# A change to a kernel

A Trainium2 kernel in Tile. Each change is traced through the code before it is run; then its result is given, and at the end why.

## The inputs

From the reference program:

~~~python
D_MODEL = 1024
BATCH = 1
SEQ = 512
DEPTH = 1
DEC_BATCH = 8
DEC_SEQ = 1
PAST_LEN = 1024
PAGE_SIZE = 128
D_MIX = D_MODEL
D_A = D_MIX // 2
D_B = D_MIX - D_A
H_A = 4
DV_A = D_A // H_A
DK_A = DV_A // 2
GATE_RANK = 16
GATE_TEMP = 16.0
GLA_CHUNK = 64
H_B = 8
HD_B = D_B // H_B
DILATED_GROUPS = ((128, 1), (512, 4), (2048, 16))
WINDOW = 2048
ATTN_BLOCK = 128
N_BUCKETS = 32
MAX_EXACT = 16
MAX_DISTANCE = 2048
LN_EPS = 1e-5
RMS_EPS = 1e-6
DEEPNORM_ALPHA = (2.0 * DEPTH) ** 0.25
DEEPNORM_BETA = (8.0 * DEPTH) ** -0.25
SPLITS = (H_A * DK_A, H_A * DK_A, D_A, GATE_RANK, D_A, D_B, D_B, D_B, D_B)
D_IN = 256 + 256 + 512 + 16 + 512 + 512 + 512 + 512 + 512
kernel_name = "hymba_gla_dilated_swa_deepnorm_step"
F32 = jnp.float32
_drawn_inputs = setup_inputs
def setup_inputs(seed: int = 0) -> dict:
    key = jax.random.key(seed)
    ks = jax.random.split(key, 14)
    w_past = min(WINDOW, PAST_LEN)
    x_prompt = jax.random.normal(ks[0], (BATCH, SEQ, D_MODEL), F32)
    x_sample = jax.random.normal(ks[1], (DEC_BATCH, DEC_SEQ, D_MODEL), F32)
    state_gla = 0.5 * jax.random.normal(ks[2], (DEPTH, DEC_BATCH, H_A, DK_A, DV_A), F32)
    cache_k_win = jax.random.normal(ks[3], (DEPTH, DEC_BATCH, w_past, H_B, HD_B), F32)
    cache_v_win = jax.random.normal(ks[4], (DEPTH, DEC_BATCH, w_past, H_B, HD_B), F32)
    col_scale = np.ones((D_IN,), np.float32)
    offs = np.cumsum((0,) + SPLITS)
    col_scale[offs[2]:offs[3]] = DEEPNORM_BETA
    col_scale[offs[7]:offs[8]] = DEEPNORM_BETA
    w_in = jax.random.normal(ks[5], (DEPTH, D_MODEL, D_IN), F32) * (D_MODEL ** -0.5) * jnp.asarray(col_scale)
    w_alpha2 = jax.random.normal(ks[6], (DEPTH, GATE_RANK, H_A * DK_A), F32) * (GATE_RANK ** -0.5)
    b_alpha = 0.1 * jax.random.normal(ks[7], (DEPTH, H_A * DK_A), F32)
    gla_norm_g = 1.0 + 0.02 * jax.random.normal(ks[8], (DEPTH, DV_A), F32)
    w_out = jax.random.normal(ks[9], (DEPTH, D_MIX, D_MODEL), F32) * (D_MIX ** -0.5) * DEEPNORM_BETA
    ln_g = 1.0 + 0.02 * jax.random.normal(ks[10], (DEPTH, D_MODEL), F32)
    ln_b = 0.02 * jax.random.normal(ks[11], (DEPTH, D_MODEL), F32)
    rel_bias = 0.5 * jax.random.normal(ks[12], (N_BUCKETS, H_B), F32)
    return {"x_prompt": x_prompt, "x_sample": x_sample, "state_gla": state_gla,
            "cache_k_win": cache_k_win, "cache_v_win": cache_v_win,
            "w_in": w_in, "w_alpha2": w_alpha2, "b_alpha": b_alpha, "gla_norm_g": gla_norm_g,
            "w_out": w_out, "ln_g": ln_g, "ln_b": ln_b, "rel_bias": rel_bias}
def setup_inputs(seed=0):
    import zlib
    import numpy as np
    out = dict(_drawn_inputs(seed))
    spreads = {}
    factors = {'cache_k_win': 3.086, 'gla_norm_g': 8.0, 'ln_g': 2.857, 'ln_b': 2.83, 'rel_bias': 5.071}
    for name, (base, spread) in spreads.items():
        noise = np.random.default_rng([zlib.crc32(name.encode()), seed]).standard_normal(out[name].shape)
        drawn = base * np.exp(spread * noise) if base else spread * noise
        out[name] = __import__('jax').numpy.asarray(drawn.astype(out[name].dtype))
    for name, factor in factors.items():
        out[name] = (out[name] * factor).astype(out[name].dtype)
    return out
~~~

## The kernel

This version passes the check below. Parts that the changes do not touch are left out, as marked.

~~~python
import math
from collections import defaultdict
from contextlib import ExitStack
import numpy as np
import concourse.bass as bass
import concourse.tile as tile
from concourse import mybir
from concourse._compat import with_exitstack
F32 = mybir.dt.float32
F32R = mybir.dt.float32r
I32 = mybir.dt.int32
BF16 = mybir.dt.bfloat16
U8 = mybir.dt.uint8
AF = mybir.ActivationFunctionType
ALU = mybir.AluOpType
AX = mybir.AxisListType
P = 128
DM = 1024
KT = DM // P
NP = 512
NB = 8
NT = NP + NB
TW = (NP // 2 + NB, NP // 2)
TS = (slice(0, TW[0]), slice(TW[0], NT))
TT = NP // P
Q0, QN = (0, P, TW[0], TW[0] + P), (P, P + NB, P, P)
HA, HB = 4, 8
GW = 256
ALPHA = 2.0 ** 0.25
LN_EPS = 1e-5
RMS_EPS = 1e-6
LEVELS = (32, 16, 8, 4, 2, 1)
CH = 64
NC = NP // CH
NEG = -1.0e30
OFF = dict(qa=0, ka=256, va=512, za=1024, ga=1040, qb=1552, kb=2064, vb=2576, gb=3088)
D_IN = 3600
C_ID = 0
C_ONE = 128
C_BLK = 129
C_E2 = 131
C_PN = 259
C_LN = 291
C_AV = 355
C_SG = 419
C_MB = 547
C_W = 675
C_M = len(LEVELS) * 32 + CH
T_N = 512
T_P = 768
T_R = 35
T_D = T_N + 128
T_W = T_D + 258
N_WARM = 7
ROWS = 66
SLOTS = dict(
    g=23,
    w=8, r=3,
    sv=4,
    pt=2, far=5, tp=2, vp=2,
    t2=2, st=3,
    pr=4,
    t1=5, ob=3,
    m=6)
BANKS = dict(d=3, s=3, t=2)
FROM_POOL = 2500.0
TO_PE, FROM_PE, OTHER, AFTER_DMA, WITHIN = 600.0, 250.0, 150.0, 500.0, 120.0
LATE = 1000.0
SWITCH = 140
RING = 8
PIECE = 256
SPARE = 800.0
ORDER = "qa0 qb0 qb1 qb2 qb3 kb0 kb1 vb0 kb2 kb3 gb0 vb1 gb1 gb2 va0 gb3 va1 ga0 ga1 ga2 ga3".split()
class Op:
    made = 0
    def __init__(self, eng, fn, args, kw):
        self.eng, self.fn, self.args, self.kw = eng, fn, args, kw
        Op.made += 1
        aps = [x for x in args if isinstance(x, bass.AP)]
        extra = [x for x in kw.values() if isinstance(x, bass.AP)]
        self.writes, self.reads = [aps[0]], aps[1:] + [x for k, x in kw.items() if isinstance(x, bass.AP) and k != "accum_out"]
        if "accum_out" in kw:
            self.writes.append(kw["accum_out"])
        if fn == "tensor_tensor_reduce":
            self.writes.append(self.reads.pop())
        n = max(size(x) for x in aps + extra)
        psum = any(x.tensor.space == bass.MemoryType.PSUM for x in aps)
        self.mode = None
        self.port = eng.name == "POOL" or (eng.name == "DVE" and len(aps) + len(extra) > 1 and not psum and n > 64)
        if fn == "dma_start":
            c = 640 if eng.name == "SP" else 100
            x = aps[aps[0].tensor.space == bass.MemoryType.DRAM]
            run = 4 * min(run_of(x) for x in aps)
            rate = 130 if run <= 128 else 175 if x.ap[0][1] <= 64 else 340 if run >= 4096 else 230
            self.xfer = max(4 * total(x) / rate, 200)
            self.late = 600 * (rate == 175)
        elif eng.name == "PE":
            m, n, slow = size(aps[1]), size(aps[2]), aps[2].dtype == F32
            self.mode = tuple(32 if x <= 32 else 64 if x <= 64 else P for x in (aps[1].ap[0][1], m if slow and fn != "transpose" else P))
            r0 = aps[1].offset // aps[1].ap[0][0] // 32
            c0 = aps[0].offset // aps[0].ap[0][0] // 32 if self.mode[1] < P else 0
            self.cells = [(r, k) for r in range(r0, r0 + self.mode[0] // 32) for k in range(c0, c0 + self.mode[1] // 32)]
            self.gap = 17 if slow and fn != "transpose" else 5
            if fn == "transpose":
                c = 109
            else:
                c = 2 * max(n * .8333 + 2, m * .83 + 5) if slow else max(n, 64) * .4167 + 11
        elif eng.name == "DVE":
            fast = fn in ("tensor_copy", "tensor_scalar", "memset") and not psum
            ptr = fn in ("tensor_scalar", "scalar_tensor_tensor") and any(size(x) == 1 for x in aps[1:]) and n > 1
            c = ((n / 2 if fast else n) + (155 if fn == "transpose" else 124 if ptr else 66)) / .96
        elif eng.name == "ACT":
            c = n / 1.2 + (52 if psum else 97) + 90 * (len(extra) + (fn == "mul" and len(aps) > 2))
        else:
            c = n * .87 if fn == "memset" else n * 2.15 + 100
        self.cost = c
def run_of(x):
    n = 1
    for step, c in reversed(x.ap[1:]):
        if step != n:
            break
        n *= c
    return n
def size(x):
    return math.prod(c for _, c in x.ap[1:])
def total(x):
    return math.prod(c for _, c in x.ap)
class Engine:
    def __init__(self, name, eng):
        self.name, self.eng, self.free = name, eng, 0.0
        self.port_from = self.port_to = self.last = 0.0
        self.mode, self.cells = None, {}
    def __getattr__(self, fn):
        return lambda *args, **kw: Op(self, fn, args, kw)
class Need:
    def __init__(self, tag, name, shape, dt=F32, spare=0):
        self.tags, self.name, self.shape, self.dt, self.spare = (tag,) if isinstance(tag, str) else tag, name, shape, dt, spare
class Pair:
    def __init__(self, *needs):
        self.needs = needs
class Batch(list):
    eng, mode, cells, port, gap = (property(lambda self, n=n: getattr(self[0], n)) for n in ("eng", "mode", "cells", "port", "gap"))
    cost = property(lambda self: sum(x.cost for x in self))
class At:
    def __init__(self, name, n=1):
        self.name, self.n = name, n
class Task:
    def __init__(self, gen, prio, seq):
        self.gen, self.prio, self.seq = gen, prio, seq
        self.item = self.heads = None
        self.done = False
class Plan:
    def __init__(self, nc):
        self.engines = {n: Engine(n, e) for n, e in (("PE", nc.tensor), ("DVE", nc.vector), ("ACT", nc.scalar),
                                                     ("POOL", nc.gpsimd), ("SP", nc.sync))}
        self.dma = 0.0
        self.ring = [0.0] * RING
        self.tasks, self.marks = [], defaultdict(int)
        self.slots, self.slot_of, self.uses, self.shares = {}, {}, defaultdict(dict), {}
        self.seq = self.issued = 0
    def pool(self, tag, n, pool):
        self.slots[tag] = [(pool, f"{tag}{i}", {}) for i in range(n)]
    def add(self, gen, prio):
        self.seq += 1
        self.tasks.append(Task(gen, prio, self.seq))
    def mark(self, name):
        self.marks[name] += 1
    def share(self, x, n):
        self.shares[x.tensor.name] = n
    def free(self, *xs):
        for x in xs:
            name = x.tensor.name
            self.shares[name] = self.shares.get(name, 1) - 1
            if self.shares[name] == 0:
                last = {}
                for (_, eng), end in self.uses.pop(name, {}).items():
                    last[eng] = max(last.get(eng, 0.0), end)
                tag, (pool, t, _) = self.slot_of.pop(name)
                self.slots[tag].append((pool, t, last))
    def alloc(self, need):
        for i, tag in enumerate(need.tags):
            slots = self.slots[tag]
            if len(slots) > (need.spare if i == len(need.tags) - 1 else 0):
                s = min(slots, key=lambda s: max(s[2].values(), default=0.0))
                slots.remove(s)
                pool, t, last = s
                x = pool.tile(need.shape, need.dt, name=need.name, tag=t)
                self.slot_of[x.tensor.name] = (tag, s)
                whole = (True, 0, P, 0, 1 << 30)
                self.uses[x.tensor.name] = {(whole, e): end for e, end in last.items()}
                return x
        return None
    @staticmethod
    def region(x, write):
        if x.tensor.space == bass.MemoryType.DRAM:
            return (write, 0, 1, 0, 1)
        step, n = x.ap[0]
        b = 1 if x.dtype == U8 else 2 if x.dtype == BF16 else 4
        pitch = math.prod(x.tensor.shape[1:])
        k = step // pitch if b == 4 and step % pitch == 0 else 1
        p, f = divmod(x.offset, step // k)
        return (write, p, p + (n - 1) * k + 1, f * b, (f + 1 + sum((c - 1) * s for s, c in x.ap[1:])) * b)
    def ready(self, op):
        t = 0.0
        for write, aps in ((False, op.reads), (True, op.writes)):
            for x in aps:
                _, p0, p1, f0, f1 = self.region(x, write)
                bank = x.tensor.space == bass.MemoryType.PSUM
                for ((w, q0, q1, g0, g1), e), end in self.uses[x.tensor.name].items():
                    same = e == op.eng.name
                    if w and write and x.tensor.space == bass.MemoryType.DRAM:
                        continue
                    if not same and bank or (w if same else w or write) and p0 < q1 and q0 < p1 and f0 < g1 and g0 < f1:
                        if same:
                            lat = WITHIN if e in ("DVE", "ACT") else 0.0
                        else:
                            lat = AFTER_DMA if e == "SP" else FROM_POOL if e == "POOL" else TO_PE if op.eng.name == "PE" else FROM_PE if e == "PE" else OTHER
                        t = max(t, end + lat)
        return t
    def advance(self, t):
# ... lines 221 to 223 left out
        while True:
# ... lines 225 to 243 left out
            if isinstance(t.item, Batch):
                t.heads, t.item = [(t.item, max(self.ready(op) for op in t.item))], None
                return True
            if isinstance(t.item, (Op, tuple)):
# ... lines 248 to 250 left out
                return True
    def run(self):
        while self.tasks:
            best = None
# ... lines 255 to 269 left out
            t = best[1]
            op, ready = min(t.heads, key=lambda h: self.begin(*h) + h[0].cost)
            t.heads = None
            for op in op if isinstance(op, Batch) else (op,):
                self.issue(op, self.begin(op, ready))
    def begin(self, op, ready):
        eng = op.eng
        if op.mode:
            if op.mode == eng.mode:
                return max(ready, eng.last + op.gap, *(eng.cells.get(x, 0.0) for x in op.cells))
            return max(ready, eng.free)
        start = max(eng.free, ready, self.ring[0] if op.fn == "dma_start" else 0.0)
        if op.port:
            other = self.engines["DVE" if eng.name == "POOL" else "POOL"]
            if other.port_from <= start < other.port_to:
                start = other.port_to
        return start
    def issue(self, op, start):
        eng = op.eng
        end = start + op.cost
        if op.mode:
            if op.mode != eng.mode:
                end += max(0.0, eng.free + SWITCH - start)
                eng.mode, eng.cells = op.mode, {}
            eng.last = start
            eng.cells.update((x, end) for x in op.cells)
        eng.free = max(eng.free, end)
        if op.port:
            eng.port_from, eng.port_to = start, end
        unit = "SP" if op.fn == "dma_start" else eng.name
        if unit == "SP":
            end = 300 + LATE * (self.dma > start + 1300) + op.late
            self.dma = max(self.dma, start + 1300) + op.xfer * (1.0 if start < 2700 else .8 if start < 9000 else 1)
            end += self.dma
            self.ring = self.ring[1:] + [end]
        for write, aps in ((False, op.reads), (True, op.writes)):
            for x in aps:
                self.uses[x.tensor.name][self.region(x, write), unit] = end
        getattr(eng.eng, op.fn)(*op.args, **op.kw)
        self.issued += 1
@with_exitstack
def trunk(ctx: ExitStack, tc: tile.TileContext, xT, xp, xs, state, ck, cv, w_in, wab, gnorm,
# ... lines 312 to 314 left out
    PS = bass.MemoryType.PSUM
    Op.made = 0
    plan = Plan(nc)
    T, V, S, G, D = (plan.engines[n] for n in ("PE", "DVE", "ACT", "POOL", "SP"))
    const = ctx.enter_context(tc.tile_pool(name="const", bufs=1))
    buf = ctx.enter_context(tc.tile_pool(name="buf", bufs=1))
    acc = ctx.enter_context(tc.tile_pool(name="acc", bufs=1, space=PS))
    dram = ctx.enter_context(tc.tile_pool(name="dram", bufs=1, space=bass.MemoryType.DRAM))
# ... lines 323 to 327 left out
    def bank(tag, name):
        return Need(tag, name, [P, 512])
    def cst(name, shape, dt=F32):
        return const.tile(shape, dt, name=name)
    def rsqrt(o, x, scale, eps, between=None):
        n = size(x)
        t = yield Need("m", "newton", [P, 2 * n])
        t, half = t[:x.ap[0][1], :n], t[:x.ap[0][1], n:]
        if between:
            yield S.activation(o, x, AF.Ln, scale=scale, bias=ln_eps)
# ... lines 338 to 352 left out
    def copy(o, x):
        return V.tensor_copy(o, x), S.copy(o, x)
    def split(raw, hi, lo):
        yield S.copy(hi, raw)
        yield V.tensor_tensor(lo, raw, hi.bitcast(F32), op=ALU.subtract)
    cf = cst("cf", [P, C_E2])
    ident = cf[:, C_ID:C_ID + P]
    one = cf[:, C_ONE:C_ONE + 1]
    blk = cf[:, C_BLK:C_BLK + 2]
    cm_w = cst("cm", [P, C_M // 4], I32)
    cm = cm_w.bitcast(U8)[:, :len(LEVELS) * 32].rearrange("p (l t) -> p l t", t=32)
    cm_d = cm_w.bitcast(U8)[:, len(LEVELS) * 32:]
    gn = cst("gn", [P, 1])
    keep = cst("keep", [P, P])
    same = cst("same", [P, P])
    rb_w = cst("rb", [ROWS, ROWS], F32R)
    rb = rb_w[:, :64].rearrange("p (b h) -> p b h", b=NB)
    ka_s, qa_s = cst("ka_s", [P, 2, NB]), cst("qa_s", [P, 2, NB])
    la_s = cst("la_s", [P, 2, NB])
    dg = cst("dg", [P, TT * HA])
    el = cst("el", [P, 2, NC])
    ssq, rmss = cst("ssq", [P, TT * HA]), cst("rmss", [P, TT * HA])
    q_s, k_s = cst("q_s", [P, 4, NB]), cst("k_s", [P, 4, NB])
    q_rows = cst("q_rows", [32, P])
    vnt, vat = cst("vnt", [P, 4, NB]), cst("vat", [P, 4, NB])
    lt_w = cst("lt", [P, 130])
    lt = lt_w[:, :P].rearrange("p (k r) -> p k r", k=2)
    sums_s, pn_r = cst("sums_s", [ROWS, 2]), cst("pn_r", [ROWS, 32])
    o_pv, o_bs, o_as = cst("o_pv", [P, 4, NB]), vnt, cst("o_as", [P, NB * HA])
    yts = lt[:, 0, :].rearrange("p (m b) -> p m b", b=NB)
    ga_s, gb_s = cst("ga_s", [P, 4, NB]), cst("gb_s", [P, 4, NB])
    tabr = dram.tile([HB, T_R, T_P], F32, name="tabr")
    vad = dram.tile([NB, 512], F32, name="vad")
    qsd = dram.tile([NB, 512], F32, name="qsd")
    psd_s = dram.tile([64, 256], F32, name="psd_s")
    B = {}
    def make(key, need, n=1):
        B[key] = yield need
        if n > 1:
            plan.share(B[key], n)
        mark(key)
    class Group:
        def __init__(self, src, c0, name, width):
            self.src, self.c0, self.name, self.w = src, c0, name, width
            self.more = 2 if name == "wo0_" else 0
            self.parts = width // P
            self.kk = KT // self.parts
            self.n = KT if width == P else 512 // width
            self.hi, self.lo, self.tiles = [], [], []
        def at(self, k):
            return At(self.name, k // self.n + 1)
        def load(self, i):
            raw = yield Need("r", f"raw{i}_{self.name}", [P, self.kk, self.w])
            k = (i * self.kk + KT // 2 * (self.src is w_out)) % KT
            rows = self.src[k * P:(k + self.kk) * P, self.c0:self.c0 + self.w]
            yield D.dma_start(raw, rows.rearrange("(k p) n -> p k n", p=P))
            raws.append((self, i, raw))
            mark("raw")
        def part(self, name):
            tags = ("w",)
            if self.src is w_out:
                tags += ("sv",) * (plan.marks["sample"] == 2) + ("pt",) * (plan.marks["ob1"] == 4) + ("g",)
            return (yield Need(tags, name + self.name, [P, self.kk, self.w + self.more], F32R, spare=tags[-1] == "g"))
        def split(self, i, raw):
# ... lines 417 to 425 left out
            if self.more:
                s, e = wsum[:, i * self.kk:(i + 1) * self.kk], slice(self.w, self.w + self.more)
                yield V.tensor_reduce(s, raw[:, :, :GW], axis=AX.X, op=ALU.add)
                s = s[:, :, None].to_broadcast([P, self.kk, self.more])
                yield V.tensor_copy(a[:, :, e], s)
                yield V.tensor_tensor(b[:, :, e], s, a[:, :, e].bitcast(F32), op=ALU.subtract)
                mark("wsum")
            free(raw)
        def done(self, i):
            free(*self.tiles[i])
    raws = []
    def w_group(name, i, width=P):
        return Group(w_in, OFF[name] + i * width, f"{name}{i}_", width)
# ... lines 439 to 441 left out
    order = [groups[k] for k in ORDER] + wo
    def weight_loads():
        for g in order:
            for i in range(g.parts):
                yield from g.load(i)
    def weight_splits():
        n = sum(g.parts for g in order)
        for j in range(n):
            yield At("raw", j + 1)
            g, i, raw = raws[j]
            yield from g.split(i, raw)
# ... lines 453 to 458 left out
    def clear():
        yield V.memset(keep, 1.0)
        yield V.memset(keep[:, CH:CH + 1], 0.0)
        yield G.memset(zw, 0.0)
    W3 = 3 * P
    FIRST = (("x", 0, TS[0]), ("w", 0, 1), ("x", 0, TS[1]), ("w", 1, 2), ("x", 1, TS[0]), ("x", 1, TS[1]),
             ("w", 2, 3), ("x", 2), ("w", 3, 4), ("x", 3), ("w", 4, 6), ("x", 4), ("x", 5), ("w", 6, 8), ("x", 6), ("x", 7))
    ka_raw = []
    def first_loads():
        za = w_in[:, OFF["za"]:OFF["za"] + 16].rearrange("(k p) n -> p k n", p=P)
        for n, a, *b in FIRST:
# ... lines 470 to 474 left out
            else:
# ... lines 476 to 480 left out
                if a == 0:
                    nc.scalar.preload_act_table_set("natural_log_exp_and_others")
            mark("first")
        yield D.dma_start(zw[:, :, 14:30], za)
        yield D.dma_start(wz, wab[None, 66:].to_broadcast([4, 32, 256]))
        mark("zw")
        yield D.dma_start(cf, c_f[:, :C_E2])
        add(weight_loads(), 14.7)
        B["rb_raw"] = yield Need("t1", "rb_raw", [64, NB, HB])
        for i in range(2):
            yield D.dma_start(B["rb_raw"][i * 32:i * 32 + 32], rel_bias[:, None, :].to_broadcast([32, NB, HB]))
        yield D.dma_start(cm_w, c_m)
        mark("const")
# ... lines 494 to 496 left out
    def first_splits():
        late = None
        for j, (n, a, *b) in enumerate(FIRST):
            yield At("first", max(j + 1, 2))
            if n == "x":
                c = b[0] if b else slice(0, NT)
# ... lines 503 to 564 left out
    def three(ps, k, pairs):
        for i, (l, r) in enumerate(pairs):
            yield T.matmul(ps, l, r, start=k == 0 and i == 0, stop=k == KT - 1 and i == 2)
    def halves(k, u, g):
        h, l = xh[k][:, TS[u]], xl[k][:, TS[u]]
        return (g.hi[k], h), (g.hi[k], l), (g.lo[k], h)
    def feature(g, evac):
        yield At(g.name)
        for u in range(2):
            ps = yield bank("d", f"ps_{g.name}{u}")
            for k in range(KT):
                yield from three(ps[:, :TW[u]], k, halves(k, u, g))
            add(evac(ps, u), 2)
        g.done(0)
# ... lines 579 to 595 left out
    def turned(x):
        return x.rearrange("p (r i) -> p i r", r=4)
    def straight(x):
        return x.rearrange("p (i r) -> p i r", r=4)
    def turn(ps):
        f = yield Need("t1", "feat", [P, GW])
        yield copy(f, ps[:, :GW])
        free(ps)
        o = yield bank("t", "ps_turn")
        for t in range(2):
            yield T.transpose(o[:, t * P:t * P + P], f[:, t * P:t * P + P], ident)
        return o, f
    def sample_rows(x, rows):
        ps = yield bank("t", "ps_rows")
        yield T.transpose(ps[:32, :P], x.rearrange("p m b -> p (m b)"), ident)
        yield copy(rows, ps[:32, :P])
        free(ps)
    def by_tile(x, n=4):
        return bass.AP(tensor=x.tensor, offset=x.offset, ap=[[P, n], [n * P, NB], [1, P]])
    def into(key, own, m, scale):
        def evac(ps, u):
            yield S.mul(B[key][:, m, u * 256:u * 256 + 256], ps[:, :256], scale)
            if u == 0:
                yield S.mul(own[:, m, :], ps[:, 256:TW[0]], scale)
            free(ps)
            mark(f"{key}_done")
        return evac
# ... lines 623 to 652 left out
    def dense():
        for _ in range(N_WARM):
# ... lines 655 to 657 left out
        pk = {}
        first = ("ka0", "ka1", "qa1")
        for u in range(2):
            for n in first:
                pk[n, u] = yield bank(("d", "s"), f"ps_{n}{u}")
        by_part = [(n, i) for i in range(3) for n in ("qa1", "ka0", "ka1")]
        by_group = [(n, i) for n in ("qa1", "ka0", "ka1") for i in range(3)]
        order = by_group[:3] + [x for x in by_part if x[0] != "qa1"], by_part, by_group
# ... lines 666 to 681 left out
        yield from make("qa", Need("g", "qa", [P, 2, NP]), 2)
        for n in first:
            for u in range(2):
                add((into("ka", ka_s, int(n[2]), 1.0) if n[0] == "k" else into("qa", qa_s, 1, 0.125))(pk[n, u], u), 2)
# ... lines 686 to 701 left out
    def gate_decay(pz):
# ... lines 703 to 720 left out
        parts_.append((zv[1][:, :, P:], ls, la_s))
        for j in (0, 1, 4, 2, 3):
            z, o, to = parts_[j]
            if j == 1:
                yield S.activation(ls, parts_[4][0], AF.Abs)
            if j != 4:
                yield S.activation(o, z, AF.Abs)
            yield S.activation(o, o, AF.Exp, scale=-1.0)
            yield S.activation(o, o, AF.Ln, bias=1.0)
            yield V.scalar_tensor_tensor(to, z, 0.0, o, op0=ALU.min, op1=ALU.subtract)
            if j == 4:
                mark("la_s")
                continue
            if j != 1:
                free(zp[j])
            for m in range(2):
                yield V.tensor_tensor_scan(bv[:, m, j * P:j * P + P], keep, lv[:, m, j * P:j * P + P], 0.0, ALU.mult, ALU.add)
        free(zp[1], la)
        mark("b")
    def bias_table():
        yield At("const")
        tab = dram.tile([HB, T_P], F32, name="tab")
        raw = yield Need("g", "ct_raw", [66, T_D])
        yield D.dma_start(raw, c_t[:, :T_D])
        ct = yield Need("g", "ct", [66, T_D], F32R)
        yield V.tensor_copy(ct, raw)
        free(raw)
        tsb = yield Need("g", "tsb", [HB, T_P])
        yield V.memset(tsb[:, T_N:T_P - P], NEG)
        yield At("rb")
        for c, to in ((slice(0, T_N), slice(0, T_N)), (slice(T_N, T_D), slice(T_P - P, T_P))):
            pt = yield bank("t", "ps_tab")
            yield T.matmul(pt[:HB, :c.stop - c.start], rb[:, 0, :], ct[:, c], start=True, stop=True)
            yield copy(tsb[:, to], pt[:HB, :c.stop - c.start])
            free(pt)
        yield D.dma_start(tab, tsb)
        free(ct, tsb)
        yield D.dma_start(tabr, tab[:, None, :].to_broadcast([HB, T_R, T_P]))
        mark("tab")
    def gla_levels():
        yield At("b")
        for n in ("ks0", "ks1"):
            yield At("zero_" + n)
        b, qa, ka = B["b"], B["qa"], B["ka"]
        B["qs"] = yield Need("g", "qs", [P, 2, 2, NP // 2])
        made = []
        for li, h in enumerate(LEVELS):
            W = NP // (2 * h)
            bv = b.rearrange("p (w x) -> p w x", x=2 * h)
            d = yield Need("g", f"d{h}", [P, 2 * NP])
            dv = d.rearrange("p (m w u h) -> p m w u h", m=2, u=2, h=h)
            if h > 1:
                yield V.tensor_tensor(d.rearrange("p (w x) -> p w x", x=2 * h), bv,
                                      bv[:, :, h - 1:h].to_broadcast([P, 2 * W, 2 * h]), op=ALU.subtract)
            else:
                bm = b.rearrange("p (m w u h) -> p m w u h", m=2, u=2, h=h)
                yield V.tensor_tensor(dv[:, :, :, 1, :], bm[:, :, :, 1, :], bm[:, :, :, 0, :], op=ALU.subtract)
            yield S.activation(dv[:, :, :, 1, :], dv[:, :, :, 1, :], AF.Exp, scale=1.0 / 16)
            if h > 1:
                yield S.activation(dv[:, :, :, 0, :], dv[:, :, :, 0, :], AF.Exp, scale=-1.0 / 16)
            yield At("ka_done", 4)
            yield At("qa_done", 4)
            yield At("level", li // 2)
            qv = qa.rearrange("p m (w u h) -> p m w u h", u=2, h=h)
            kv = ka.rearrange("p m (w u h) -> p m w u h", u=2, h=h)
            qs, ks = B["qs"][:, li % 2], B[f"ks{li % 2}"]
            yield V.tensor_tensor(qs.rearrange("p m (w h) -> p m w h", h=h), qv[:, :, :, 1, :], dv[:, :, :, 1, :], op=ALU.mult)
            if h > 1:
                yield V.tensor_tensor(ks.rearrange("p m (w u h) -> p m w u h", u=2, h=h)[:, :, :, 0, :],
                                      kv[:, :, :, 0, :], dv[:, :, :, 0, :], op=ALU.mult)
            free(d)
            made.append((li, h, ks if h > 1 else ka, qs))
            if li % 2:
                add(gla_level(made), 46.7)
                made = []
        free(b)
        yield At("level", len(LEVELS) // 2)
        free(*(B[n] for n in ("ks0", "ks1", "qs", "ka")))
        mark("levels_out")
        yield At("level_done", 2 * len(LEVELS))
        yield At("dg")
        mark("att")
    def gla_level(made):
# ... lines 804 to 812 left out
        for h2 in range(2):
            for i, (li, h, _, _) in enumerate(made):
                x = ps[h2][:, i * 8 * w:(i + 1) * 8 * w].rearrange("p (c w) -> p c w", w=w)
                o = B["near"][:, h2].rearrange("p c (w u h) -> p c w u h", u=2, h=h)[:, :, :, 1, :]
                mk = cm[:, li, :].rearrange("p (w h) -> p w h", h=h)[:, None].to_broadcast([P, 8, 32 // h, h])
                yield V.copy_predicated(o, mk, x.rearrange("p c (w h) -> p c w h", h=h))
                mark("level_done")
            free(ps[h2])
    def gla_diagonal():
# ... lines 822 to 827 left out
        for cc in range(2):
# ... lines 829 to 838 left out
        for h2 in range(2):
            yield V.tensor_tensor(B["near"][:, h2], eye[:, None, :].to_broadcast([P, 8, CH]),
                                  dg.rearrange("p (c u) -> p c u", u=2)[:, :, h2:h2 + 1].to_broadcast([P, 8, CH]), op=ALU.mult)
        free(eye)
        mark("dg")
    def gla_state():
# ... lines 845 to 851 left out
        for c in (slice(0, NC), slice(NC, 2 * NC)):
            yield V.tensor_tensor(kdw[:, c], bw[:, c, CH - 1:CH].to_broadcast([P, NC, CH]), bw[:, c], op=ALU.subtract)
        yield S.activation(kd, kd, AF.Exp, scale=1.0 / 16)
        for m in range(2):
# ... lines 856 to 871 left out
        for cc in range(2):
# ... lines 873 to 913 left out
        def half(h2, i, m, j):
            g = (j + h2) % 2 * CH
            return po[h2, i, m][g:g + CH]
# ... lines 917 to 974 left out
    def keys_out(ps, m, u):
        if m % 2 + u == 0:
            yield from make(f"kw{m // 2}", Need("g", f"kw{m // 2}", [P, 2, NP]))
        yield At(f"kw{m // 2}")
        yield V.transpose(B[f"kw{m // 2}"][:, m % 2, u * 256:u * 256 + 256], ps[:, :256])
        free(ps)
        mark(f"kw_in{m // 2}")
    def keys_store(i):
        yield At(f"kw_in{i}", 4)
        kw = B[f"kw{i}"].rearrange("p m (b j) -> p m b j", j=32)
        for m in range(2):
            for a in range(4):
                c = (2 * i + m) * P + a * 32
                yield D.dma_start(kw_p[:, c:c + 32].rearrange("(b i) j -> i b j", i=32), kw[a * 32:a * 32 + 32, m])
        free(B[f"kw{i}"])
# ... lines 990 to 1003 left out
        def evac_f(ps, f):
            c = slice(i * GW + f * P, i * GW + f * P + P)
            yield copy(vat[:, 2 * i + f, :], ps[:, GW:TW[0]])
            mark("vat")
            ps, f_t = yield from turn(ps)
            free(f_t)
            yield copy(B["va0"][:, :, c], ps[:, :GW].rearrange("p (t c) -> p t c", t=2))
            mark("va_done")
            free(ps)
        def evac(ps, t):
            yield copy(B["va1"][:, t - 2, i * GW:i * GW + GW], ps)
            free(ps)
            mark("va_done")
        return evac_f, evac
    def vb_into(i):
        def evac_f(ps, f):
            yield copy(vnt[:, 2 * i + f, :], ps[:, GW:TW[0]])
            mark("vnt")
            ps, raw = yield from turn(ps)
            free(raw)
            yield copy(B[f"v{i}"][:, :2, f * P:f * P + P], ps[:, :GW].rearrange("p (t c) -> p t c", t=2))
            free(ps)
            mark(f"vb{i}")
        def evac(ps, t):
            yield copy(B[f"v{i}"][:, t, :], ps)
            free(ps)
            mark(f"vb{i}")
        return evac_f, evac
    def values_turn(g):
        yield At(f"vb{g}", 4)
        vp = yield Need("vp", f"vp{g}", [P, 2, GW])
        B[f"vp{g}"] = vp
        x = B[f"v{g}"]
        step = x.ap[0][0]
        for r in range(4):
            yield D.dma_start(vp[r * 32:r * 32 + 32], bass.AP(tensor=x.tensor, offset=x.offset + r * step, ap=[[4 * step, 32], [GW, 2], [1, GW]]))
            mark(f"vp{g}")
        free(x)
    def values_store(g):
        yield At(f"vb{g}", 4)
        yield D.dma_start(vw_p[:, g * GW:g * GW + GW].rearrange("(t p) c -> p t c", p=P), B[f"v{g}"])
        free(B[f"v{g}"])
    def strips():
        yield At("tab")
        yield At("qb", 1)
        for h0, pi in ((0, 0), (0, 1), (4, 0), (4, 1)):
            for h in range(h0, h0 + 4):
                yield At(f"kb{h // 2}{pi}")
                strip = yield Need("st", f"strip{h}{pi}", [P, 256 + 64 * pi])
                plan.share(strip, 2)
                B["strip", h, pi] = strip
                row = tabr[h]
                yield D.dma_start(strip[:, 64 * pi:], bass.AP(tensor=row.tensor, offset=row.offset + T_N - P - 1, ap=[[T_P - 1, 4], [T_P - 4, 32], [1, 256]]))
                if pi:
                    yield D.dma_start(strip[:, :64], bass.AP(tensor=row.tensor, offset=row.offset + T_P - P + 31, ap=[[0, 4], [T_P - 1, 32], [1, 64]]))
                mark(f"strip{h}{pi}")
    def scores(m, pi):
        qt = (2 * pi, 2 * pi + 1)
        for v in range(2):
            yield At(f"strip{2 * m + v}{pi}")
        yield At(f"qb{m}{pi}")
        for u in range(pi + 1):
            yield At(f"kb{m}{u}")
        every = [(v, q) for v in range(2) for q in (qt if pi else qt[:1])]
        pr = yield Pair(*(Need("pr", f"pr{2 * m + v}{q}", [P, 256 + 32 * (q - 1) if pi else 384]) for v, q in every))
        ps = yield Pair(*(bank(("s", "d"), f"ps_s{2 * m + v}{q}") for v, q in every))
        pr, ps = ({(v, q): z[every.index((v, q if pi else qt[0]))] for v in range(2) for q in qt} for z in (pr, ps))
        kp, qx, qk = B[f"kp{m}"], [B[f"q{x}{m // 2}"] for x in "hl"], B[f"qk{m // 2}"]
        far = [32 * max(q - 1, 0) for q in range(TT)]
        cols = {q: slice(P, 384) if q == 1 else slice(0, P if q == 0 else 256 + far[q]) for q in qt}
        yield Batch(T.matmul(ps[v, q][:, cols[q].start + far[q]:cols[q].stop], qx[a][v * 64:v * 64 + 64, m % 2, q * P:q * P + P],
                             kp[v * 64:v * 64 + 64, b, max(q - 1, 0) * P:(q + 1) * P], start=i == 0 and q != 1, stop=i == 2, skip_group_check=True)
                    for q in qt for i, (a, b) in enumerate(((0, 0), (0, 1), (1, 0))) for v in range(2))
        if pi:
            yield Batch(T.matmul(ps[v, q][r * 32:r * 32 + 32, :far[q]], qk[v * 64:v * 64 + 64, 0, m % 2, (q - 2) * P + r * 32:(q - 2) * P + r * 32 + 32],
                                 qk[v * 64:v * 64 + 64, 1, m % 2, r:(q - 1) * P:4],
                                 start=False, stop=True, skip_group_check=True) for q in qt for v in range(2) for r in range(4))
            free(qk)
        free(kp, *qx)
        for v in range(2):
            if not pi:
                plan.share(ps[v, qt[0]], 2)
                plan.share(pr[v, qt[0]], 2)
            for q in qt:
                add(softmax(2 * m + v, q, ps[v, q], pr[v, q], cols[q]), 31 + m // 2 / 5 + pi / 10 + m % 2 / 50)
    def softmax(h, q, ps_all, pr_all, cols):
        ps, pr = ps_all[:, cols], pr_all[:, cols]
        pi, j = q // 2, q % 2
        n, far = cols.stop - cols.start, 32 * max(q - 1, 0)
        strip = B["strip", h, pi]
        ms = yield Need("m", f"ms{h}{q}", [P, 2])
        mx, sums = ms[:, 0:1], ms[:, 1:2]
        yield V.tensor_tensor_reduce(pr, ps, strip[:, 256 + 64 * pi - n:], -1.0, 3.0e38, ALU.add, ALU.min, mx)
        free(ps_all, strip)
        yield S.activation(pr, pr, AF.Exp, bias=mx, scale=-1.0, accum_out=sums)
        yield V.reciprocal(sums, sums)
        yield V.tensor_scalar(pr, pr, sums, None, op0=ALU.mult), S.mul(pr, pr, sums)
# ... lines 1101 to 1105 left out
        if far:
# ... lines 1107 to 1114 left out
            if far == 32:
                yield V.tensor_tensor(to.rearrange("p (r i) -> p r i", i=32), x[:, None, :].to_broadcast([P, 4, 32]),
                                      same.rearrange("p (r i) -> p r i", i=32), op=ALU.mult)
            else:
                yield V.tensor_tensor(to.rearrange("p (k r i) -> p k r i", r=4, i=32),
                                      x.rearrange("p (k i) -> p k i", i=32)[:, :, None, :].to_broadcast([P, 2, 4, 32]),
                                      same.rearrange("p (r i) -> p r i", i=32)[:, None].to_broadcast([P, 2, 4, 32]), op=ALU.mult)
            free(tp)
        pt = yield bank("t", f"ps_pt{h}{q}")
# ... lines 1124 to 1131 left out
    def weighted(g, pi):
# ... lines 1133 to 1142 left out
        pts = [B[f"pt{h // 2}{pi}"][:, h % 2] for h in hs]
        soon, both, late = (0, P), (0, 256), (P, 256)
        if pi:
            far = [B[f"far{h}"] for h in hs]
            parts_ = [(vp, 0, far, 0, both), (vp, 1, far, 256, late), (v, 1, pts, 0, soon), (v, 2, pts, P, both), (v, 3, pts, 384, late)]
        else:
            parts_ = [(v, 0, pts, 0, both), (v, 1, pts, 256, late)]
        yield Batch(T.matmul(pv[h % 2 * 64:h % 2 * 64 + 64, h // 2 * GW + c0:h // 2 * GW + c1], x[:, k, h * 64:h * 64 + 64],
                             p[h][:, c:c + c1 - c0], start=n == 0 and h < 2, stop=n == len(parts_) - 1, skip_group_check=True)
# ... lines 1152 to 1162 left out
    def sample_queries():
        yield At("qb", 8)
        yield from sample_rows(q_s, q_rows)
        yield D.dma_start(by_tile(qsd), q_rows)
        for bi in range(NB):
            past = yield Need("sv", f"past{bi}", [P, 2, 512])
            yield D.dma_start(past, ck[bi])
            qbc = yield Need("t2", f"qbc{bi}", [P, 512])
            yield D.dma_start(qbc, qsd[bi:bi + 1, :].to_broadcast([P, 512]))
            add(sample_logit(bi, past, qbc), 17.8)
    def sample_logit(bi, past, qbc):
        for k in range(2):
            for c in range(0, 512, PIECE):
                x = past[:, k, c:c + PIECE]
                yield G.tensor_tensor(x, x, qbc[:, c:c + PIECE], op=ALU.mult)
        free(qbc)
        for k in range(2):
            yield V.tensor_reduce(lt[:, k, bi * 8:bi * 8 + 8], past[:, k].rearrange("p (h d) -> p h d", d=64), axis=AX.X, op=ALU.add)
        free(past)
        mark("lt")
# ... lines 1183 to 1192 left out
        yield V.tensor_tensor(prod, q_rows, k_rows, op=ALU.mult)
# ... lines 1194 to 1215 left out
        yield V.tensor_reduce(mx_s, sl_, axis=AX.X, op=ALU.max, negate=True)
        p_s = yield Need("t2", "p_s", [64, 257])
        yield S.activation(p_s, sl_, AF.Exp, bias=mx_s, accum_out=sum_s)
        free(ps)
        yield V.reciprocal(sum_s, sum_s)
        yield V.tensor_scalar(p_s, p_s, sum_s, None, op0=ALU.mult)
# ... lines 1222 to 1232 left out
        yield V.tensor_tensor(o_bs, o_bs, o_pv, op=ALU.add)
        mark("o_bs")
        mark("sample")
    def sample_values():
        yield At("psd_s")
        for bi in range(NB):
            vv = yield Need("sv", f"vv{bi}", [P, 2, 512])
            yield D.dma_start(vv, cv[bi])
            pb = yield Need("sv", f"pb{bi}", [P, 4, 256])
            row = psd_s[bi * 8:bi * 8 + 8, :]
            for h2 in range(2):
                yield D.dma_start(pb[h2 * 64:h2 * 64 + 64],
                                  bass.AP(tensor=row.tensor, offset=row.offset + h2 * 256, ap=[[0, 64], [512, 4], [1, 256]]))
            add(sample_value(bi, vv, pb), 10.8)
        mark("sv_free")
    def sample_value(bi, vv, pb):
        vf = vv.rearrange("p k f -> p (k f)")
        pf = pb.rearrange("p m k -> p (m k)")
        for c in range(0, 2 * 512, PIECE):
            x = vf[:, c:c + PIECE]
            yield G.tensor_tensor(x, x, pf[:, c:c + PIECE], op=ALU.mult)
        free(pb)
        yield V.tensor_reduce(o_pv[:, :, bi], vf.rearrange("p (m k) -> p m k", m=4), axis=AX.X, op=ALU.add)
        free(vv)
        mark("o_pv")
# ... lines 1258 to 1262 left out
        yield S.activation(a_s, la_s, AF.Exp, scale=1.0 / 16)
# ... lines 1264 to 1266 left out
        yield V.tensor_tensor(qd, qa_s, a_s, op=ALU.mult)
        yield V.tensor_tensor(qk, qa_s, ka_s, op=ALU.mult)
# ... lines 1269 to 1317 left out
        to = yield Need("t1", "to_rows", [ROWS, P])
# ... lines 1319 to 1329 left out
        yield S.activation(sq, o_r, AF.Square, accum_out=ss)
        free(sq)
        yield from rsqrt(rs, ss, 1.0 / P, RMS_EPS)
        yield V.tensor_scalar(o_r, o_r, rs, None, op0=ALU.mult)
# ... lines 1334 to 1358 left out
    def mix_tiles(n, u):
        if n == "a":
            yield At(f"ga{u}_done", 4)
            yield At(f"oa_done{2 * u}")
        else:
            yield At(f"ob0{2 * u}")
            yield At(f"gb0{2 * u}")
        for x in "hl":
            yield from make(f"m{x}{n}{u}", Need("g", f"m{x}{n}{u}", [P, 4, TW[u]] if n == "a" else [P, 2, NT], F32R))
# ... lines 1368 to 1377 left out
        for h2, to, of in ((0, slice(0, P), slice(0, P)), (1, slice(0, CH), slice(CH, P)), (1, slice(CH, P), slice(0, CH))):
# ... lines 1379 to 1385 left out
    def mix_of(n, u, k):
        if n == "a":
            return [B[f"m{x}a{u}"][:, k, :] for x in "hl"]
        return [B[f"m{x}b{k // 2}"][:, k % 2, TS[u]] for x in "hl"]
# ... lines 1390 to 1402 left out
    def mix_sample_a():
        yield At("ga_s", 4)
        yield At("o_as")
        yield At("mla0")
        gas = ga_s.rearrange("p h b -> p b h")
        yield V.scalar_tensor_tensor(gas, o_as.rearrange("p (b h) -> p b h", h=HA), gn, gas, op0=ALU.mult, op1=ALU.mult)
        yield from split(ga_s, B["mha0"][:, :, GW:], B["mla0"][:, :, GW:])
        mark("mix_sa")
    def mix_sample_b():
        yield At("gb_s", 4)
        yield At("o_bs")
        yield At("mlb0")
        yield At("mlb1")
        yield V.tensor_tensor(gb_s, gb_s, o_bs, op=ALU.mult)
        for g in range(2):
            yield from split(gb_s[:, 2 * g:2 * g + 2], *(B[f"m{x}b{g}"][:, :, GW:TW[0]] for x in "hl"))
        mark("mix_sb")
    def ln_rows():
        yield At("y0_done", 1)
        for n, src in (("gamma", ln_g), ("beta", ln_b)):
            B[n] = yield Need("g", n, [P, DM])
            yield D.dma_start(B[n], src.to_broadcast([P, DM]))
            mark("ln")
    def residual(t):
        if t in (2, 3):
            yield At("y0_done", 4)
        else:
            yield At("wo0_", 1)
        y = yield Need("g", f"y{t}", [P, DM])
        B["y", t] = y
        B["stats", t] = cst(f"stats{t}", [P, 4, 6])
        yield D.dma_start(y, xp[t * P:t * P + P, :])
        mark(f"y{t}")
    def seed(t, c):
        ps = yield bank(("d", "s"), f"ps_y{t}{c // GW}")
        ps = ps[:, :GW]
        yield T.matmul(ps, mix_of("b", t // 2, 0)[0][:, :P], wo[c // 512].hi[0][:, :GW], start=True, stop=True)
        yield At(f"y{t}")
        yield S.mul(ps, B["y", t][:, c:c + GW], ALPHA)
        add(seed_sum(B["y", t][:, c:c + GW]), 13.2)
        return ps
    mean, less, q, half, dev, sx, ss, root = (cst(f"tail{i}", [P, 1]) for i in range(8))
    def seed_sum(x):
        yield V.tensor_reduce(sx, x, axis=AX.X, op=ALU.add)
        yield V.tensor_scalar(sx, sx, ALPHA / DM, None, op0=ALU.mult)
        mark("seed_sum")
# ... lines 1449 to 1462 left out
        yield V.tensor_scalar(q, q, 0.75, LN_EPS, op0=ALU.mult, op1=ALU.add)
# ... lines 1464 to 1473 left out
        yield S.activation(sq, ps, AF.Square, bias=less, accum_out=ss)
        yield At("early_centre")
        yield S.activation(root, ss, AF.Ln, scale=1.0 / DM, bias=q)
        yield V.tensor_scalar(half, ss, -0.5 / DM, dev, op0=ALU.mult, op1=ALU.add)
        yield V.scalar_tensor_tensor(y[:, x], ps, mean, B["gamma"][:, x], op0=ALU.subtract, op1=ALU.mult)
        yield S.activation(root, root, AF.Exp, scale=-0.5)
        free(sq)
        yield V.tensor_scalar(half, root, root, half, op0=ALU.mult, op1=ALU.mult)
        yield V.tensor_scalar(half, half, 1.5, root, op0=ALU.add, op1=ALU.mult)
# ... lines 1483 to 1510 left out
    def out_first(*units):
        ps = []
        for g, f in units:
            ps.append((yield bank(("d", "s"), f"ps_yf{g}{f}")))
            yield from out_half(g, f, ps[-1], range(4))
        for (g, f), p in zip(units, ps):
            yield from out_half(g, f, p, range(4, KT))
            add(out_turn(g, f, p), 2)
    def out_half(g, f, ps, ks):
        w, c = wo[g // 2], g % 2 * GW + f * P
        for k in ks:
            yield w.at(k)
            yield At(f"mix_b0{k}") if k < 4 else At("mix_a0", 2)
            yield At(f"mix_s{'ba'[k // 4]}")
            mh, ml = mix_of("ba"[k // 4], 0, k % 4)
            hi, lo = w.hi[k][:, c:c + P], w.lo[k][:, c:c + P]
            yield from three(ps[:, :TW[0]], k, ((hi, mh), (lo, mh), (hi, ml)))
# ... lines 1528 to 1545 left out
    def out_evac(t, g, ps):
        yield At(f"y{t}")
        y, st = B["y", t], B["stats", t]
        c = slice(g * GW, g * GW + size(ps))
        yield V.scalar_tensor_tensor(y[:, c], y[:, c], ALPHA, ps, op0=ALU.mult, op1=ALU.add)
        free(ps)
        for i in range(g, g + size(ps) // GW):
            yield V.bn_stats(st[:, i, :], y[:, i * GW:i * GW + GW])
            mark(f"y{t}_done")
        if plan.marks[f"y{t}_done"] == 4:
            add(norm(t), 9)
# ... lines 1557 to 1561 left out
        for i, src in enumerate((ln_g, ln_b)):
# ... lines 1563 to 1578 left out
        yield S.activation(sq, y, AF.Square, accum_out=sums[:, 1:2])
# ... lines 1580 to 1585 left out
        yield V.scalar_tensor_tensor(y, y, rstd, gamma, op0=ALU.mult, op1=ALU.mult)
        yield V.tensor_tensor(y, y, beta, op=ALU.add)
# ... lines 1588 to 1593 left out
        def centre():
            yield At("ln", 2)
            yield V.scalar_tensor_tensor(y, y, mv[:, 0:1], B["gamma"], op0=ALU.subtract, op1=ALU.mult)
            mark(f"centred{t}")
# ... lines 1598 to 1632 left out
    for pi in range(2):
# ... lines 1634 to 1646 left out
def bucket(dist):
    d = np.maximum(dist.astype(np.float32), np.float32(1.0))
    lg = np.float32(16) + np.log(d / np.float32(16)) / np.float32(math.log(128.0)) * np.float32(16)
    return np.where(dist < 16, dist, np.minimum(lg.astype(np.int32), 31))
def count(dist):
    c = (dist <= 128).astype(int) + ((dist % 4 == 0) & (dist <= 512)) + ((dist % 16 == 0) & (dist <= 2048))
    return np.where(dist < 0, 0, c)
# ... lines 1654 to 1684 left out
_OUTS = [((512, 1024), (1, 512, 1024)), ((8, 1024), (8, 1, 1024)), ((256, 128), (1, 1, 4, 64, 128)),
         ((2048, 128), (1, 8, 4, 64, 128)), ((512, 512), (1, 1, 512, 8, 64)), ((512, 512), (1, 1, 512, 8, 64)),
         ((8, 512), (1, 8, 1, 8, 64)), ((8, 512), (1, 8, 1, 8, 64))]
def kernel(x_prompt, x_sample, state_gla, cache_k_win, cache_v_win, w_in, w_alpha2, b_alpha, gla_norm_g,
# ... lines 1689 to 1693 left out
    A = np.asarray
# ... lines 1695 to 1697 left out
    def keys(c):
        c = A(c).reshape(8, 1024, 512)
        c = np.concatenate([c[:, 896:], c[:, 512:896:4], c[:, 0:512:16]], axis=1)
        return c.reshape(8, 2, 128, 512).transpose(0, 2, 1, 3)
    def values(c):
        c = keys(c).transpose(0, 2, 1, 3).reshape(8, 256, 4, 128)
        return c.transpose(0, 3, 2, 1).reshape(8, 128, 2, 512)
# ... lines 1705 to 1714 left out
    for name, a in ins.items():
        a = np.ascontiguousarray(a)
        arrays[f"in_{name}_dram"] = a
        args.append(nc.dram_tensor(f"in_{name}_dram", a.shape, _mybir.dt.from_np(a.dtype), kind="ExternalInput").ap())
    for i, (shape, _) in enumerate(_OUTS):
        args.append(nc.dram_tensor(f"out_{i}_dram", shape, F32, kind="ExternalOutput").ap())
# ... lines 1721 to 1725 left out
~~~

## The check

Each version is built for the chip and then run in the instruction-level simulator with its race detector on. The run must end, and the outputs must be finite and agree with the reference within bounds. A version can fail by a data race, a semaphore race, a deadlock, NaN or inf, wrong values, a read of memory that it has not written, or a refusal by the build. The simulator fills memory that was never written with NaN and refuses most reads of bytes that still belong to an earlier tile. Tile gives a tile its slot at its first write; tiles of one tag take their slots in the order in which the code first writes them, while other ready work may be reordered; a deadlock over slots is found when the kernel is built. The race detector takes semaphore waits and drains, with what follows from them, as order. Queue order serves between TensorE's matmuls and transposes, except in the row-tile case below; on another engine it does not order a compute instruction's write after an earlier compute instruction's read, whatever the distance. It also counts as data races, when nothing orders them, two engines on one PSUM bank and 32-partition quadrant, reads included; two matmuls from different row tiles of one tiling mode into one bank and quadrant; and two Pool instructions in which different Q7 cores both read or both write the same 16 partitions, the cores being counted from each operand's start partition. A wait on an engine's compute instruction covers its earlier compute instructions. Most reads of SBUF or PSUM bytes last written under another tensor's name are refused, padding included.

## Change 1, to the kernel above

~~~diff
--- before.py
+++ after.py
@@ -48,7 +48,8 @@
 C_M = len(LEVELS) * 32 + CH
 T_N = 512
 T_P = 768
-T_R = 35
+T_R = T_P + 4
+T_S = 320
 T_D = T_N + 128
 T_W = T_D + 258
 N_WARM = 7
@@ -91,9 +92,10 @@
             c = 640 if eng.name == "SP" else 100
             x = aps[aps[0].tensor.space == bass.MemoryType.DRAM]
             run = 4 * min(run_of(x) for x in aps)
-            rate = 130 if run <= 128 else 175 if x.ap[0][1] <= 64 else 340 if run >= 4096 else 230
-            self.xfer = max(4 * total(x) / rate, 200)
-            self.late = 600 * (rate == 175)
+            run = min(run, 4096)
+            k = max(j for j in range(1, 17) if all(outer(x) % j == 0 for x in aps))
+            self.xfer = 4 * total(x) / run * max(13, 8.4 + .0368 * run) / k
+            self.late = 0
         elif eng.name == "PE":
             m, n, slow = size(aps[1]), size(aps[2]), aps[2].dtype == F32
             self.mode = tuple(32 if x <= 32 else 64 if x <= 64 else P for x in (aps[1].ap[0][1], m if slow and fn != "transpose" else P))
@@ -108,7 +110,7 @@
         elif eng.name == "DVE":
             fast = fn in ("tensor_copy", "tensor_scalar", "memset") and not psum
             ptr = fn in ("tensor_scalar", "scalar_tensor_tensor") and any(size(x) == 1 for x in aps[1:]) and n > 1
-            c = ((n / 2 if fast else n) + (155 if fn == "transpose" else 124 if ptr else 66)) / .96
+            c = ((n / 2 if fast else n) + (92 if fn == "transpose" else 124 if ptr else 66)) / .96
         elif eng.name == "ACT":
             c = n / 1.2 + (52 if psum else 97) + 90 * (len(extra) + (fn == "mul" and len(aps) > 2))
         else:
@@ -121,6 +123,8 @@
             break
         n *= c
     return n
+def outer(x):
+    return next((c for _, c in x.ap if c != 1), 1)
 def size(x):
     return math.prod(c for _, c in x.ap[1:])
 def total(x):
@@ -381,7 +385,7 @@
     o_pv, o_bs, o_as = cst("o_pv", [P, 4, NB]), vnt, cst("o_as", [P, NB * HA])
     yts = lt[:, 0, :].rearrange("p (m b) -> p m b", b=NB)
     ga_s, gb_s = cst("ga_s", [P, 4, NB]), cst("gb_s", [P, 4, NB])
-    tabr = dram.tile([HB, T_R, T_P], F32, name="tabr")
+    tabx = dram.tile([HB, P, T_S], F32, name="tabx")
     vad = dram.tile([NB, 512], F32, name="vad")
     qsd = dram.tile([NB, 512], F32, name="qsd")
     psd_s = dram.tile([64, 256], F32, name="psd_s")
@@ -739,7 +743,8 @@
         mark("b")
     def bias_table():
         yield At("const")
-        tab = dram.tile([HB, T_P], F32, name="tab")
+        tab = dram.tile([HB, 4 * (T_R - 1)], F32, name="tab")
+        tabf = dram.tile([HB, 4, P], F32, name="tabf")
         raw = yield Need("g", "ct_raw", [66, T_D])
         yield D.dma_start(raw, c_t[:, :T_D])
         ct = yield Need("g", "ct", [66, T_D], F32R)
@@ -753,9 +758,13 @@
             yield T.matmul(pt[:HB, :c.stop - c.start], rb[:, 0, :], ct[:, c], start=True, stop=True)
             yield copy(tsb[:, to], pt[:HB, :c.stop - c.start])
             free(pt)
-        yield D.dma_start(tab, tsb)
+        yield D.dma_start(bass.AP(tensor=tab.tensor, offset=tab.offset, ap=[[4 * (T_R - 1), HB], [T_R, 4], [1, T_N]]),
+                          tsb[:, None, :T_N].to_broadcast([HB, 4, T_N]))
+        yield D.dma_start(tabf, tsb[:, None, T_P - P:].to_broadcast([HB, 4, P]))
         free(ct, tsb)
-        yield D.dma_start(tabr, tab[:, None, :].to_broadcast([HB, T_R, T_P]))
+        for src, first, row, step, c, n in ((tab, T_N - P - 1, T_R - 1, -4, T_S - 256, 256), (tabf, 31, P, -1, 0, T_S - 256)):
+            yield D.dma_start(bass.AP(tensor=tabx.tensor, offset=tabx.offset + c, ap=[[T_S, 32], [32 * T_S, 4 * HB], [1, n]]),
+                              bass.AP(tensor=src.tensor, offset=src.offset + first, ap=[[step, 32], [row, 4 * HB], [1, n]]))
         mark("tab")
     def gla_levels():
         yield At("b")
@@ -1052,10 +1061,7 @@
                 strip = yield Need("st", f"strip{h}{pi}", [P, 256 + 64 * pi])
                 plan.share(strip, 2)
                 B["strip", h, pi] = strip
-                row = tabr[h]
-                yield D.dma_start(strip[:, 64 * pi:], bass.AP(tensor=row.tensor, offset=row.offset + T_N - P - 1, ap=[[T_P - 1, 4], [T_P - 4, 32], [1, 256]]))
-                if pi:
-                    yield D.dma_start(strip[:, :64], bass.AP(tensor=row.tensor, offset=row.offset + T_P - P + 31, ap=[[0, 4], [T_P - 1, 32], [1, 64]]))
+                yield D.dma_start(strip, tabx[h][:, T_S - 256 - 64 * pi:])
                 mark(f"strip{h}{pi}")
     def scores(m, pi):
         qt = (2 * pi, 2 * pi + 1)
~~~

### Trace

1. The diff, in order.
 - Constants: `T_R` goes from 35 to 772 and `T_S = 320` is new.
 - `Op` cost model: a new `xfer` formula, `late = 0`, a cheaper DVE transpose, and a new helper `outer`. Only planned times are touched.
 - DRAM tiles: `tabr` [8, 35, 768] is replaced by `tabx` [8, 128, 320].
 - `bias_table`: `tab` becomes [8, 3084], `tabf` [8, 4, 128] is new. Two stores come from `tsb`, then two DRAM-to-DRAM copies go into `tabx`.
 - `strips`: one plain load of `tabx[h]` per strip replaces one or two skewed loads from `tabr`. Tag `st` keeps its shape.

2. Cost model. Could the new arithmetic fail? `k = max(j for j in range(1, 17) if all(outer(x) % j == 0 for x in aps))` always admits j = 1, and `run_of` is at least 1, so no division by zero occurs. For the `tab` store, both outer dims are 8, so k = 8. `rate` was used only on the removed lines. The planned order may shift. Tile still generates the semaphores, but slot order under the new timing cannot be formed from the printed lines (`advance` and `run` are partly left out).

3. What the old table gave. `tsb` is [8, 768]. Columns 0..511 and 640..767 come from the two matmuls through `copy(tsb[:, to], ...)`, and `yield V.memset(tsb[:, T_N:T_P - P], NEG)` fills 512..639. The old store `D.dma_start(tab, tsb)` carried all 768 columns. The old strip read used offset 383 with steps 767, 764, 1. At partition r*32 + i, column c, that is row r+i and table column 383 - r - 4i + c. At r = 0, i = 0, c = 255 this is 638; at r = 3, i = 31, c = 0 it is 256. So the old strip took columns 256..638, the NEG part among them.

4. The new index mapping. Does the new skew give the same column? The store writes copy r of head h at h*3084 + r*772. The read uses `first` = 383, `step` = -4, `row` = 771 and 32 values hr = 4h + r: address 383 - 4i + 771*hr + c = h*3084 + r*771 + 383 - 4i + c. Relative to copy r this is column 383 - r - 4i + c.
 - First trip (h = 0, r = 0, i = 0): columns 383..638.
 - Middle (r = 1, i = 16): 318..573.
 - Last (r = 3, i = 31): 256..511.
 The columns agree with step 3. The highest address, hr = 31, i = 0, c = 255, is 23901 + 383 + 255 = 24539, below 8*3084 = 24672. The lowest is 383 - 124 = 259. Bounds hold.

5. Are those columns written? The store's destination is `ap=[[4 * (T_R - 1), HB], [T_R, 4], [1, T_N]]` and its source `tsb[:, None, :T_N]`: 512 columns per copy. For h = 0 the written ranges are 0..511, 772..1283, 1544..2055 and 2316..2827. Elements 512..771, 1284..1543, 2056..2315 and 2828..3083 of every head are not written by this store. The read at r = 0, i = 0 covers 383..638, so 512..638 lies in the gap. For r = 1, i = 0 it covers 771 + 383 = 1154 to 1409, and 1284..1409 lies in the gap. For r = 3, i = 31 it is 2313 - 124 + 383 = 2572 to 2827, which is fully written.

6. Does any other line fill the gap? `tab` is a local name of `bias_table`; after its allocation the printed body names it only in the store and in the tuple that reads it, and the whole generator is printed. The memset of NEG lands in `tsb`, SBUF, columns 512..639, which neither store now takes: the second takes `tsb[:, None, T_P - P:]`, columns 640..767. So the NEG columns never leave SBUF. The copy into `tabx` reads DRAM that nothing has written, on every schedule.

7. The far table, `tabf`. The store puts 128 columns in each of 4 copies, all of [8, 4, 128]. The read is 31 - i + 128*hr + c with c below 64: columns 0..94 of a copy. The old read was 640 + 31 - i + c for all r. Equal, and all written.

8. `tabx` layout. Destination address is c + 320*i + 10240*hr. With hr = 4h + r this is h*40960 + (32r + i)*320 + c, so partition 32r + i of head h, the strip's order. The first copy has columns 64..319, the second 0..63: disjoint, together the whole row. `tabx[h][:, T_S - 256 - 64 * pi:]` is 64.. (256 wide) for pi = 0 and 0.. (320 wide) for pi = 1, matching the strip shapes [128, 256] and [128, 320].

9. Ordering of the new DMAs. The Trainium skill states that two DMAs through one engine are not ordered and that the dependent one needs the earlier one's completion semaphore. All these accesses are to Tile tiles: the hand-built APs carry `tab.tensor`, `tabf.tensor` and `tabx.tensor`, so Tile records read-after-write between stores, copies and strip loads and emits the waits. `free(ct, tsb)` follows both stores in issue order, and the reuse of its `g` slot waits on their release. No destination names an element twice, and the zero step in `tsb` is a source, which the skill allows.

10. Operand legality. SBUF source partitions come from dim 0, 8 partitions, then a step-0 dim and a run of 512. Shapes agree: 8x4x512, 8x4x128, 32x32x256 and 32x32x64 on both sides. A negative step is only on DRAM. Descriptors number about 1024 runs per copy, far below the skill's 65,535 per engine. No fault here.

11. What would follow from the gap. The strip's high columns serve as the causal mask: `tensor_tensor_reduce(pr, ps, strip[:, 256 + 64 * pi - n:], ...)` with n = 256 for q = 1 uses them all. NaN in them would go on to `pr`, the Exp and its sums. That lies downstream of the unwritten read in step 5.

12. Weighing. The one certain fault is that the stores into `tab` end at column 511 while the first copy into `tabx` reads to column 638. It is met at that DMA, before any strip load or softmax. NaN on the way is its consequence and the second-ranked outcome, should only the values be noticed. The forecast is a failure by reading memory that was never written.

Verdict before the run: it reads memory that it has not written, or goes out of bounds (chance of passing: 4 in 100).

### Result

The version was refused by the build.

~~~text
ValueError: I-449: neuron-cc cannot compile the DMA traced at kernel.py:312. Its source access pattern on tab_287 is [[-4, 32], [771, 32], [1, 256]] ([step, count] in elements, after Bass reshaped it to match the other side), starting at element 383. Dim 0 has a step of -4, and only a later dim may step backwards through DRAM. Issue one DMA for each step of dim 0, or copy in forward order and reorder afterwards (a matmul with a flipped identity reverses the partitions of finite values).
  line 1729, in kernel: r = _run(nc, [arrays], core_ids=[0])
~~~

## Trying a fix

The build refuses the copy from `tab` into `tabx`: its source begins with [-4, 32], and a backward step may not stand in dim 0. The change's loop puts `[step, 32]` first, with `step` -4 for `tab` and -1 for `tabf`, so both copies have the slip. Step 10 passed these steps. A repair can walk i in a later dim on both sides: the 32 head-and-copy values go outermost, with steps 771 or 128 in the source and 32 * 320 = 10240 in `tabx`. Every element pair stays the same, so no reversal is needed. The refusal also hides step 5's gap: reads reach column 383 + 255 = 638 of a copy, while the store ends at 511. Storing `T_P - P` = 640 columns carries the NEG part too.

~~~diff
--- before.py
+++ after.py
@@ -759,11 +759,11 @@
             yield copy(tsb[:, to], pt[:HB, :c.stop - c.start])
             free(pt)
-        yield D.dma_start(bass.AP(tensor=tab.tensor, offset=tab.offset, ap=[[4 * (T_R - 1), HB], [T_R, 4], [1, T_N]]),
-                          tsb[:, None, :T_N].to_broadcast([HB, 4, T_N]))
+        yield D.dma_start(bass.AP(tensor=tab.tensor, offset=tab.offset, ap=[[4 * (T_R - 1), HB], [T_R, 4], [1, T_P - P]]),
+                          tsb[:, None, :T_P - P].to_broadcast([HB, 4, T_P - P]))
         yield D.dma_start(tabf, tsb[:, None, T_P - P:].to_broadcast([HB, 4, P]))
         free(ct, tsb)
         for src, first, row, step, c, n in ((tab, T_N - P - 1, T_R - 1, -4, T_S - 256, 256), (tabf, 31, P, -1, 0, T_S - 256)):
-            yield D.dma_start(bass.AP(tensor=tabx.tensor, offset=tabx.offset + c, ap=[[T_S, 32], [32 * T_S, 4 * HB], [1, n]]),
-                              bass.AP(tensor=src.tensor, offset=src.offset + first, ap=[[step, 32], [row, 4 * HB], [1, n]]))
+            yield D.dma_start(bass.AP(tensor=tabx.tensor, offset=tabx.offset + c, ap=[[32 * T_S, 4 * HB], [T_S, 32], [1, n]]),
+                              bass.AP(tensor=src.tensor, offset=src.offset + first, ap=[[row, 4 * HB], [step, 32], [1, n]]))
         mark("tab")
     def gla_levels():
~~~

Both copies now start with a positive step, 771 or 128, and step backwards only in dim 1, which the message allows. The store fills columns 0..639 of each copy; the last ends at 2316 + 640 = 2956, inside 3084, and copies 772 apart do not overlap. `tsb` has all 640 columns written. The remaining risk is the planned order under the new cost model, which could bring a slot deadlock that the refusal hid; it weighs less than the closed faults. Chance of passing: 80 in 100.

The patched version passed the check.

The passing run confirms that the build accepts both reordered copies and that the check finds no fault with the wider store; the patched version was not run on a chip. The patch cures the refusal, adds no order and keeps the change whole, storing 128 more columns per copy. The wider store was not tested alone, so its need rests on the arithmetic. One DMA for each of dim 0's 32 steps, as the message offers, would be another repair of the refusal; the gap would still need the wider store.

## Why change 1 failed

The deciding rule comes from the message: dim 0 of this DRAM source pattern may not step backwards, while a later dim may. The removed strip loads were safe from it because none of their dims had a negative step. The gap in `tab` has its own rule: a copy may read only what a store has filled. Before the change, `D.dma_start(tab, tsb)` carried the whole row.

On a chip. The build refuses this version, so no program exists and nothing reaches a chip.

The trace in hindsight. Step 10 went wrong. It says "A negative step is only on DRAM" and ends with "No fault here", taking DRAM to allow a backward step in any dim. No printed rule was brought to support that. The place to stop was `ap=[[step, 32], [row, 4 * HB], [1, n]]`: the removed strip loads stepped backwards in no dim (767, 764, 1 and 0, 767, 1), so a backward outermost step was new in this change.

Step 12 then ranked the unwritten read first, although a refusal by the build comes before any read. Steps 4 to 6 are sound on the gap: columns 512 to 638 are read and the store ends at 511. The patched version does not have that fault, since it stores 640 columns; no run showed the fault itself. Step 2's closing doubt about slot order plays no part in the result.

To carry over. When a change rewrites a DMA's access pattern by hand, check the sign of the step in each dim, outermost first: by the message, dim 0 of a DRAM source pattern may not step backwards, though a later dim may. Rank a build refusal ahead of any fault met in the run.
